# A change to a kernel

A Trainium2 kernel in Tile. Each change is traced through the code before it is run; then its result is given, and at the end why.

## The inputs

From the reference program:

~~~python
D_MODEL = 1024
BATCH = 1
SEQ = 512
DEPTH = 2
CHUNK = 64
MEM_LEN = 256
N_A_LAYERS = DEPTH // 2
N_B_LAYERS = DEPTH - N_A_LAYERS
MEM_HEADS = 4
MEM_HEAD_DIM = 64
MEM_W = MEM_HEADS * MEM_HEAD_DIM
MAIN_W = D_MODEL - MEM_W
CONV_W = MAIN_W
CONV_K = 3
DIFF_HEAD_DIM = 64
DIFF_HEADS = MAIN_W // (2 * DIFF_HEAD_DIM)
DIFF_QK = DIFF_HEADS * DIFF_HEAD_DIM
ROPE_DIM = DIFF_HEAD_DIM // 4
ROPE_THETA = 500000.0
D_FF = 4 * D_MODEL
Q_BLOCK = 128
EPS = 1e-6
SUBLN_EPS = 1e-5
DEPTH_2 = 1
D_MIX = D_MODEL
CONV_CH = D_MIX // 2
CONV_GROUPS = 8
CONV_WIDTH = 31
SB_HEADS = 8
SB_HEAD_DIM = 64
SB_WIDTH = SB_HEADS * SB_HEAD_DIM
D_FF_2 = int(math.ceil((8 * D_MODEL / 3) / 256) * 256)
IN_COLS = 2 * CONV_CH + 3 * SB_WIDTH
_drawn_inputs = setup_inputs
def setup_inputs(seed=0):
    out = dict(first_inputs(seed))
    for name, value in second_inputs(seed + 1).items():
        if name != "x":
            out[name + "_2"] = value
    return out
def setup_inputs(seed=0):
    import zlib
    import numpy as np
    out = dict(_drawn_inputs(seed))
    spreads = {}
    factors = {'norm_mlp': 3.811,
     'b_q_norm': 8.0,
     'b_subln': 45.368,
     'kv_norm': 5.144,
     'k_norm': 8.0,
     'mem_norm': 8.0,
     'mem_q_norm': 8.0,
     'mem_k_norm': 8.0,
     'conv_b_2': 22.424,
     'conv_ln_g_2': 117.511,
     'conv_ln_b_2': 200.0,
     'g_pre_mix_2': 8.0,
     'attn_norm_g_2': 64.0,
     'g_post_mix_2': 31.494,
     'g_pre_ffn_2': 24.734,
     'g_post_ffn_2': 34.996}
    for name, (base, spread) in spreads.items():
        noise = np.random.default_rng([zlib.crc32(name.encode()), seed]).standard_normal(out[name].shape)
        drawn = base * np.exp(spread * noise) if base else spread * noise
        out[name] = __import__('jax').numpy.asarray(drawn.astype(out[name].dtype))
    for name, factor in factors.items():
        out[name] = (out[name] * factor).astype(out[name].dtype)
    return out
~~~

## The kernel

This version passes the check below. Parts that the changes do not touch are left out, as marked.

~~~python
import math
from contextlib import ExitStack
import numpy as np
import concourse.bass as bass
import concourse.tile as tile
from concourse import mybir
F32 = mybir.dt.float32
F32R = mybir.dt.float32r
BF16 = mybir.dt.bfloat16
AF = mybir.ActivationFunctionType
ALU = mybir.AluOpType
AX = mybir.AxisListType
PSUM = bass.MemoryType.PSUM
P = 128
T = 512
D = 1024
KD = D // P
M = 256
# ... lines 19 to 22 left out
CW = 1024
# ... lines 24 to 45 left out
NCST = _n
def shape_constants():
# ... lines 48 to 52 left out
    two = (i[:, None] // 64 == np.arange(2)[None, :]).astype(np.float32)
# ... lines 54 to 69 left out
    ang = (np.arange(T, dtype=np.float32)[:, None] * inv[None, :]).astype(np.float32)
    co, si = np.cos(ang).T, np.sin(ang).T
    put("cos", np.tile(co, (16, 1)))
    put("sin", np.tile(np.concatenate([-si, si]), (8, 1)))
    return {"cst" + k: np.concatenate([c[n] for n, _ in v], axis=1).astype(np.float32) for k, v in CSTS.items()}
# ... lines 75 to 88 stand in the diff
class Token:
    def __init__(self, live, tag):
        self.live, self.tag = live, tag
        live[tag] += 1
    def __del__(self):
        self.live[self.tag] -= 1
class View:
    def __init__(self, ap, token=None):
        self.ap, self.token = ap, token
        self.tensor, self.shape, self.dtype, self.space = ap.tensor, ap.shape, ap.dtype, ap.space
    def __getitem__(self, i):
        return View(self.ap[i], self.token)
    def rearrange(self, *a, **k):
        return View(self.ap.rearrange(*a, **k), self.token)
    def bitcast(self, dt):
        return View(self.ap.bitcast(dt), self.token)
    def spread(self, shape):
        return View(self.ap.unsqueeze(2).to_broadcast(shape), self.token)
# ... lines 107 to 118 left out
        one = sum(x.free_size() == 1 for x in ins) if n > 1 else 0
# ... lines 120 to 123 left out
        two = name in ("tensor_copy", "tensor_scalar") and all(x.space != PSUM for x in [out] + ins)
# ... lines 125 to 145 left out
class Unit:
    def __init__(self, ap, body, gain=None, before=None):
        self.ap, self.body, self.gain, self.before, self.last = ap, body, gain, before, False
class K:
    def __init__(self, ctx, tc, a, out, stage=99):
# ... lines 151 to 153 left out
        self.cp = pool("cp", 1)
        self.wr = pool("wr", 3)
        self.wh = pool("wh", 3)
# ... lines 157 to 167 stand in the diff
        self.phase_stack = None
        ctx.enter_context(tc.manual_schedule())
        self.run(stage)
    def name(self, s):
        self.uid += 1
        return f"{s}_{self.uid}"
    def phase(self, *pools):
        if self.phase_stack is not None:
# ... lines 176 to 196 stand in the diff
        b = View(self.ps.tile([P, n], F32, tag="b", name=self.name(s), padded_shape=[P, T]))
        self.live["b"] += 1
        self.busy[b.tensor.name] = self.bank_free.pop(0)
        return b
    def drop(self, *banks):
        for b in banks:
            self.live["b"] -= 1
            self.bank_free.append(self.busy[b.tensor.name])
# ... lines 205 to 207 left out
    def when(self, *tiles, **tags):
        return tiles, tags
    def free(self, **tags):
        return all(self.live[t] + (min(n, FEW) if self.tight else n) <= CAP[t] for t, n in tags.items())
# ... lines 212 to 271 left out
    def until(self, test, soft=False):
        n = 0
        while not test():
            went, soonest = self.step()
            if not went:
                if soonest < NEVER:
                    self.now = max(self.now, soonest)
                elif soft:
                    return
                elif not self.tight:
                    self.tight = True
                    continue
            self.tight = False
            n += 1
            assert n < 3000, (self.flags, [g.__name__ for g in self.active], len(self.queue), self.live)
    def need(self, *flags):
        self.until(lambda: self.flags.issuperset(flags))
    def written(self, *tiles):
        self.until(lambda: self.at(tiles) < NEVER)
    def flag(self, f):
        self.flags.add(f)
    def add(self, ap, body, gain=None, before=None):
        self.units.append(Unit(ap, body, gain, before))
# ... lines 295 to 319 left out
    def high(self, to, src, scale=None):
        if scale is None:
            self.act.activation(to[0], src, AF.Copy)
        else:
            self.act.activation(to[0], src, AF.Copy, scale=scale)
    def low(self, to, src, scale=None):
        if scale is None:
            self.dve.tensor_sub(to[1], src, to[0].bitcast(F32))
        else:
            self.dve.scalar_tensor_tensor(to[1], src, scale, to[0].bitcast(F32), op0=ALU.mult, op1=ALU.subtract)
    def split(self, to, src, scale=None):
        self.high(to, src, scale)
        self.low(to, src, scale)
    def split_later(self, to, src, scale=None, f=None):
# ... lines 334 to 351 left out
    def cut(self, c):
        raw, gain = self.raw[c], self.units[c].gain
# ... lines 354 to 369 left out
    def mm3(self, ps, w, x, first, last, **kw):
        mm = self.pe.matmul
        mm(ps, w[0], x[0], start=first, stop=False, **kw)
        mm(ps, w[0], x[1], start=False, stop=False, **kw)
        mm(ps, w[1], x[0], start=False, stop=last, **kw)
    def gemm(self, ap, xs, evac, gain=None, need=(), room=0):
        def body(w):
            x = xs()
            k = len(x)
            self.until(lambda: self.free(b=1))
            ps = self.bank()
            for i in range(k):
                sl = slice(i * P, (i + 1) * P)
                self.written(*x[i])
                self.mm3(ps, (w[0][:, sl], w[1][:, sl]), x[i], i == 0, i == k - 1)
                if i % SLICE == SLICE - 1 or i == k - 1:
                    yield
            self.need(*need)
            self.until(lambda: self.free(u=room), soft=True)
# ... lines 389 to 414 stand in the diff
                    self.need(*need)
# ... lines 416 to 421 stand in the diff
        r0, a, b = t(n, "r0")[:rows], t(n, "ra")[:rows], t(n, "rb")[:rows]
        self.act.activation(a, m, AF.Ln, bias=self.eps[eps][:rows] if eps else 0.0)
        self.act.activation(r0, a, AF.Exp, scale=-0.5)
        self.act.activation(a, r0, AF.Square, scale=math.sqrt(0.5))
        yield self.when(a)
        self.dve.scalar_tensor_tensor(b, m, float(eps), a, op0=ALU.add, op1=ALU.mult)
        self.dve.scalar_tensor_tensor(dst, b, -1.5, r0, op0=ALU.add, op1=ALU.mult)
    def mul_neg(self, dst, src, nr):
        self.dve.scalar_tensor_tensor(dst, src, -1.0, nr, op0=ALU.mult, op1=ALU.mult)
    def sum_begin(self):
        self.acc, self.nsq = None, 0
    def sum_add(self, src):
        sq = self.tmp(s="sq")
# ... lines 435 to 442 left out
    def norm_end(self, f, heads=False, tokens=False):
        mm = self.pe.matmul
        acc, last = self.acc, self.last
        yield self.when(acc, last, b=RESERVE + 1 + tokens)
# ... lines 447 to 449 left out
        if tokens:
            mt = self.bank(4, "mt")
            for i in range(4):
                sl = slice(i * P, (i + 1) * P)
# ... lines 454 to 484 left out
    def norm_input(self, src, gain=None):
# ... lines 486 to 489 left out
    def run(self, stage):
# ... lines 491 to 501 left out
        self.tr = cp.tile([P, 4], F32, name="tr")
        self.ebt = View(cp.tile([P, 4], F32, name="ebt"))
        self.cst = cp.tile([P, NCST], F32, name="cst")
# ... lines 505 to 531 left out
        t = self.fp["cst"].tile([P, n], F32, name="cst" + which)
# ... lines 533 to 545 left out
    def plan_mem(self, first):
        nc, a = self.nc, self.a
        st = {"m": {}, "mn": []}
        def start():
            gains = self.v("mem_norm")
            for d in range(KD):
# ... lines 552 to 555 left out
                sq = self.tmp(M, "msq")
# ... lines 557 to 572 left out
        def evac(ps):
            mr = self.cp.tile([P, 2], F32, name="mr")
            self.until(lambda: self.free(b=1))
            pr = self.bank(2, "mms")
            for i in range(2):
                self.pe.matmul(pr[:, i:i + 1], st["acc"][:, i * P:(i + 1) * P], self.onesd[:, 0:1], start=True, stop=True)
            self.mem = [([self.pair(M, "kT") for _ in range(2)], [self.pair(M, "v") for _ in range(2)]) for _ in range(2)]
            def rest():
                yield self.when(pr)
                yield from self.neg_rstd(mr, pr, EPS, 2)
                self.drop(pr)
                for l in range(2):
                    for i in range(2):
                        self.spawn(self.mem_keys(l, i, ps[2 * l + i], mr, self.mem[l][0], self.mem[l][1][i]))
            st.clear()
            self.spawn(rest())
        for d in range(KD):
            def body(w, d=d):
                if d == 0:
                    self.until(lambda: self.free(b=4))
                    st["ps"] = [self.bank(s="mkv") for _ in range(4)]
                self.until(lambda: len(st["mn"]) > d)
                x = st["mn"][d]
                for l in range(2):
                    lc = slice(l * T, (l + 1) * T)
                    for i in range(2):
                        sl = slice(i * P, (i + 1) * P)
                        self.mm3(st["ps"][2 * l + i], (x[0][:, sl], x[1][:, sl]), (w[0][:, lc], w[1][:, lc]), d == 0, d == KD - 1)
                    yield
                if d == KD - 1:
                    evac(st["ps"])
            self.add(a["w_mem"][d], body, before=load(d))
    def mem_keys(self, l, i, ps, mr, kT, v):
# ... lines 606 to 609 left out
        sq = self.tmp(M, "ksq")
# ... lines 611 to 620 left out
        yield self.when(kn, b=RESERVE + 1)
        pt = self.bank(M, "kt")
# ... lines 623 to 625 left out
        sl = slice(i * P, (i + 1) * P)
# ... lines 627 to 630 left out
    def gained(self, st, key, ps, gain):
        vg, sq = self.tmp(s="vg"), self.tmp(s="hsq")
        self.act.activation(vg, ps, AF.Copy, scale=gain)
# ... lines 634 to 638 left out
        for n, key in enumerate(keys):
# ... lines 640 to 648 left out
        for n, key in enumerate(keys):
# ... lines 650 to 653 left out
        yield self.when(sq, b=RESERVE + 1)
# ... lines 655 to 674 left out
    def k_norm(self, st, out, f):
# ... lines 676 to 683 left out
        yield from self.neg_rstd(r, m, 0, rows=4)
# ... lines 685 to 690 left out
        for u in range(2):
# ... lines 692 to 697 left out
            w = st.pop(f"rk{u}")
            self.mul_neg(w, w, b)
            self.drop(b)
            k = out[f"k{u}"] = self.pair(s="k")
            self.split_later(k, w)
            del w
        del rh
        yield self.when(*out["k0"], *out["k1"])
        self.flag(f)
    def mem_item(self, t, i, l, qd, st, E, f):
# ... lines 708 to 732 stand in the diff
        for b in range(2):
            sl = slice(b * M, (b + 1) * M)
            self.dve.tensor_scalar(e[:, sl], e[:, sl], rs[:, b:b + 1], None, op0=ALU.mult)
        yield self.when(e, b=RESERVE + 1)
        pt = self.bank(s="ptr")
# ... lines 738 to 764 stand in the diff
            self.mem[l] = None
    def mem_queries(self, l, E):
        qd = {}
        def queries(t):
            def evac(ps):
                r = qd[f"r{t}"] = View(self.kp.tile([P, 8, 2], F32, tag="rq", name=self.name("rq")))
                own = {}
                self.gained(own, "q", ps, self.v(f"mem_q{l}"))
                self.spawn(self.q_norm(own.pop("sq"), r, 0))
                self.spawn(self.half(own, "q", qd, f"m{t}", f"qm{l}{t}"))
                E[6 + t] = self.pair(s="mo")
                st = {}
                for i in range(4):
                    self.later(self.mem_item(t, i, l, qd, st, E[6 + t], f"mo{l}{t}"), f"qm{l}{t}", f"mem{l}0", f"mem{l}1")
            return evac
        return [queries(t) for t in range(2)]
    def plan_a(self):
        nc, a, w = self.nc, self.a, self.a["a_w_in"]
        E = {}
        xs = lambda: self.xn
        st = [{} for _ in range(6)]
# ... lines 786 to 791 left out
        def eh(i):
            def f(ps):
# ... lines 794 to 796 left out
                y = st[i]["y"] = self.tmp(s="y")
                self.act.activation(y, u, AF.Copy, scale=cw[:, 2:3])
                for n in (1, 2):
                    self.dve.scalar_tensor_tensor(y[:, n:], u[:, :T - n], cw[:, 2 - n:3 - n], y[:, n:], op0=ALU.mult, op1=ALU.add)
                self.mul_neg(y, y, self.nr)
            return f
        def eb(i):
            def f(ps):
                y = st[i].pop("y")
                self.dve.tensor_mul(y, ps, y)
                E[i] = self.pair(s="E")
                self.split(E[i], y)
            return f
# ... lines 810 to 816 stand in the diff
                    self.sum_begin()
                    self.spawn(inputs())
                for d in ((0,), (1,), (2, 3), (4, 5), (6, 7))[c]:
                    self.x[d] = self.tmp(s="x")
                    nc.sync.dma_start(self.x[d].ap, a["xT"][d * P:(d + 1) * P])
                    self.came(self.x[d], T)
            return f
        def rest():
            nc.sync.dma_start(self.vec[:, NFIRST:], a["vec"][:, NFIRST:])
            nc.sync.dma_start(self.cst, a["cst"])
            self.came(self.cst, NCST + NVEC)
        def inputs():
            for d in range(KD):
# ... lines 830 to 836 left out
        for c in range(5):
            def body(wt, c=c):
# ... lines 839 to 841 left out
                for k in range(wt[0].shape[1] // T):
# ... lines 843 to 846 left out
                    for i in range(4):
                        wc = slice(k * T + i * P, k * T + (i + 1) * P)
# ... lines 849 to 865 left out
        def evac(d):
            def f(ps):
                if d == 0:
                    self.sum_begin()
                    self.xnext = []
                self.dve.tensor_add(self.x[d], self.x[d], ps)
                self.xnext.append(self.norm_input(self.x[d], self.v("norm_mlp0")[:, d:d + 1]))
                if d == KD - 1:
                    E.clear()
                    self.xn, self.xnext = self.xnext, None
                    self.spawn(self.norm_end("nm0"))
            return f
# ... lines 878 to 882 left out
    def plan_mlp(self, l, gain, f, **kw):
        nc, a = self.nc, self.a
        us = {}
        def up(c, i):
            def evac(ps):
                t = self.tmp(s="u")
                self.mul_neg(t, ps, self.nr)
                self.dve.scalar_tensor_tensor(t, t, 0.0, t, op0=ALU.max, op1=ALU.mult)
                us[c, i] = self.pair(s="us")
                self.split(us[c, i], t)
            return evac
        def down(c, d):
            def evac(ps):
                self.dve.tensor_add(self.x[d], self.x[d], ps)
                if d == KD - 1:
                    for i in range(8):
                        del us[c, i]
                if c < 3:
                    return
                if d == 0:
                    self.sum_begin()
                    self.xnext = []
                self.xnext.append(self.norm_input(self.x[d], None if gain is None else gain[:, d:d + 1]))
                self.store(d)
                if d == KD - 1:
                    self.xn, self.xnext = self.xnext, None
                    self.spawn(self.norm_end(f, **kw))
            return evac
        for c in range(4):
            for i in range(8):
                self.gemm(a[f"w_up{l}"][8 * c + i], lambda: self.xn, up(c, i), need=(f"nm{l}",))
            if c == 3:
                self.last_use()
            for d in range(KD):
                self.gemm(a[f"w_down{l}"][8 * c + d], lambda c=c: [us[c, i] for i in range(8)], down(c, d))
    def plan_b(self):
        nc, a = self.nc, self.a
        gkv, gq = self.v("kv_norm"), self.v("norm_mix1")
        xs = lambda: self.xn
        qk = [{} for _ in range(3)]
        E, V, tab = {}, {}, {}
# ... lines 924 to 930 stand in the diff
            self.rmask = self.const(self.fp["cst"], "rmask", BF16, tab["rmask"])
            self.cmask = self.const(self.fp["cst"], "cmask", BF16, tab["cmask"])
            lp = self.v("b_lam")
            pr = self.tmp(P, "lp")
# ... lines 935 to 937 left out
            self.dve.tensor_reduce(ls, pr.rearrange("p (i d) -> p i d", i=2), axis=AX.X, op=ALU.add)
# ... lines 939 to 942 left out
            self.dve.tensor_scalar(self.coef[:, 1:2], self.coef[:, 1:2], -LAM_INIT, None, op0=ALU.add)
            self.gsub = self.cp.tile([P, 1], F32, name="gsub")
            self.dve.tensor_scalar(self.gsub, self.v("b_subln"), 1.0 - LAM_INIT, None, op0=ALU.mult)
        def kq(i):
            st = {}
            def keys(ps):
                begin()
                for t in range(2):
                    self.gained(st, f"k{t}", ps[t], self.v("k_norm"))
                    self.drop(ps[t])
                self.spawn(self.rope(st, tab, ("k0", "k1", "q0", "q1")))
                self.spawn(self.k_norm(st, qk[i], f"k{i}"))
            def queries(ps):
                r = qk[i]["r"] = View(self.kp.tile([P, 8, 2], F32, tag="rq", name=self.name("rq")))
                for t in range(2):
                    self.gained(st, f"q{t}", ps[t], self.v("b_q_norm"))
                    self.drop(ps[t])
                    self.spawn(self.q_norm(st.pop(f"sq{t}"), r, t))
                    self.spawn(self.half(st, f"rq{t}", qk[i], f"q{t}", f"q{t}{i}"))
                for b in range(2):
                    s = {}
# ... lines 964 to 979 stand in the diff
            cols = P if k == 6 else CW // k
            for c in range(D // cols):
                def body(wt, c=c):
                    ahead = range(c * cols // P, min(KD, (c + 2) * cols // P))
                    if self.free(u=len(ahead) + 2 * ROOM):
                        for d in ahead:
                            self.fetch(d)
                    self.need(*flags)
                    for d in ahead:
                        self.fetch(d)
                    e = [E[2 * i + b] for i in tiles for b in range(2)]
                    for f in range(cols // P):
# ... lines 992 to 1004 left out
                        else:
# ... lines 1006 to 1009 left out
                            if d == KD - 1:
                                self.xn, self.xnext = self.xnext, None
                                self.spawn(self.norm_end("nm1"))
                    if c == D // cols - 1:
                        for i in tiles:
                            del E[2 * i], E[2 * i + 1]
                self.add(w[c], body)
        n = 0
        uses = [seq for seq in B_ORDER if seq[0] != "wo"]
# ... lines 1019 to 1028 stand in the diff
                    begin()
# ... lines 1030 to 1036 stand in the diff
            if seq is uses[-1]:
                self.last_use()
    def diff_item(self, h, b, i, qk, V, st, E):
        rw = slice(64 * b, 64 * b + 64)
        n = (i + 1) * P
# ... lines 1042 to 1051 stand in the diff
            t = [self.bank(2 * M, "dsc")]
            ps = [t[0][:, :n], t[0][:, M:M + n]]
        else:
            ps = t = [self.bank(n, "dsc") for _ in range(2)]
        for m in range(2):
            q, k = qk[f"q{m}"], qk[f"k{m}"]
            self.mm3(ps[m], (q[0][rw, tk], q[1][rw, tk]), (k[0][rw, :n], k[1][rw, :n]), True, False)
            self.pe.matmul(ps[m][:, n - 64:n], self.rmask[rw], self.cmask[rw], start=False, stop=True)
        q = k = None
        qk["n"] = qk.get("n", 0) + 1
        if qk["n"] == 8:
            qk.clear()
# ... lines 1064 to 1070 left out
        yield self.when(nm)
        e = [self.tmp(n, "e") for _ in range(2)]
        for m in range(2):
            self.act.activation(e[m], ps[m], AF.Exp, bias=nm[:, m:m + 1], scale=r2[:, m:m + 1], accum_out=sums[:, m:m + 1])
        self.drop(*t)
# ... lines 1076 to 1079 left out
        self.dve.tensor_scalar(e[0], e[0], rs[:, 0:1], None, op0=ALU.mult)
        self.dve.scalar_tensor_tensor(e[0], e[1], rs[:, 1:2], e[0], op0=ALU.mult, op1=ALU.add)
        yield self.when(e[0], b=RESERVE + 1)
        pt = self.bank(n, "ptr")
# ... lines 1084 to 1110 stand in the diff
        yield self.when(p2)
        nf = self.tmp(s="nf")
        yield from self.neg_rstd(nf, p2, SUBLN_EPS)
        self.drop(p2)
        self.mul_neg(og, og, nf)
        E[h] = self.pair(s="E")
        self.split_later(E[h], og, f=f"E{h}")
    def plan_c(self):
        nc, a, w = self.nc, self.a, self.a["w_in"]
        xs = lambda: self.xn
# ... lines 1121 to 1127 stand in the diff
            self.tri = self.const(self.fp["cst"], "tri", F32R, c["tri"])
            self.nones = self.fp["cst"].tile([P, P], F32R, name="nones")
            self.dve.tensor_scalar(self.nones, self.onesd, -float(D), None, op0=ALU.mult)
            self.identb = self.const(self.fp["cst"], "identb", BF16, self.c("ident"))
            self.mnegb = self.const(self.fp["cst"], "mnegb", BF16, c["mneg"])
        def gate(i):
            def eg(ps):
                if i == 0:
                    begin()
                t = self.tmp(s="gn")
# ... lines 1138 to 1160 left out
        def qkv(i):
            def eq(ps):
                t = self.tmp(s="qt")
                self.dve.scalar_tensor_tensor(t, ps, -0.125, self.nr, op0=ALU.mult, op1=ALU.mult)
                qk[i]["q"] = self.pair(s="q")
                self.split_later(qk[i]["q"], t)
            def ek(ps):
                t = self.tmp(s="kt")
                self.mul_neg(t, ps, self.nr)
                qk[i]["k"] = self.pair(s="k")
                self.split_later(qk[i]["k"], t)
                out = {}
                for b in range(2):
                    st = {"S": {}, "A": {}}
                    for j in (3, 2, 1, 0):
# ... lines 1176 to 1188 stand in the diff
        yt = {}
        def evac(d, ps):
            if d == 0:
                self.sum_begin()
            yt[d] = self.tmp(s="yo")
            self.sum_add(ps)
            self.act.activation(yt[d], ps, AF.Copy, scale=self.v("g_post_mix")[:, d:d + 1])
            if d == KD - 1:
                E.clear()
                self.post_norm(yt, self.v("g_pre_ffn"), "nf", "np")
        st = {}
        for c in range(4):
            def body(wt, c=c):
# ... lines 1202 to 1207 left out
                for k in range(2):
# ... lines 1209 to 1211 left out
                    for i in range(4):
                        wc = slice(k * T + i * P, k * T + (i + 1) * P)
# ... lines 1214 to 1235 left out
    def conv_norm(self, ys, E):
# ... lines 1237 to 1241 left out
        sq = []
# ... lines 1243 to 1252 left out
        nf = self.tmp(s="cnr")
# ... lines 1254 to 1258 left out
        for i in range(4):
            self.act.activation(ys[i], ys[i], AF.Silu, scale=self.v("ln_g")[:, i:i + 1], bias=self.v("ln_b")[:, i:i + 1])
        self.set_table()
        del sq
        for i in range(4):
            E[f"c{i}"] = self.pair(s="ce")
            self.split(E[f"c{i}"], ys.pop(i))
        self.flag("conv")
    def stick_item(self, i, b, j, qk, V, st, out, E):
        skip = dict(skip_group_check=True)
        S, A = st["S"], st["A"]
        q, k = qk["q"], qk["k"]
# ... lines 1271 to 1277 stand in the diff
        q = k = None
        qk["n"] = qk.get("n", 0) + 1
        if qk["n"] == 8:
            qk.clear()
        yield self.when(z)
        e = self.tmp(n, "ez")
        self.act.activation(e, z, AF.Abs)
        self.act.activation(e, e, AF.Exp, scale=-1.0)
        self.act.activation(e, e, AF.Ln, bias=1.0)
# ... lines 1287 to 1293 stand in the diff
        S[j] = s
        s = e = None
        yield self.when(lambda: [x for j2 in range(j, 4) for x in S[j2]] if all(j2 in S for j2 in range(j, 4)) else None, b=0)
        for u in range(2):
            self.pe.matmul(z, self.tri, S[j][u], start=False, stop=False, **skip)
        for j2 in range(j + 1, 4):
            for u in range(2):
                self.pe.matmul(z[:, (j2 - j) * P:], self.nones, S[j2][u], start=False, stop=j2 == 3 and u == 1, **skip)
        if j == 0:
            S.clear()
        yield self.when(z)
# ... lines 1305 to 1311 stand in the diff
        A[j] = al
# ... lines 1313 to 1326 stand in the diff
        sq, og = out["sq"], out["og"]
        self.act.activation(sq[rw], po[rw], AF.Square)
        self.act.activation(og[rw], po[rw], AF.Copy, scale=self.v("attn_g")[rw, i:i + 1])
        self.drop(po)
# ... lines 1331 to 1333 left out
        yield self.when(sq, b=RESERVE + 1)
        p2 = self.bank(s="sms")
        self.pe.matmul(p2, self.c("bd64"), sq, start=True, stop=True)
        yield self.when(p2)
        nf = self.tmp(s="nf")
        yield from self.neg_rstd(nf, p2, EPS)
# ... lines 1340 to 1362 left out
    def plan_swiglu(self):
        nc, a = self.nc, self.a
        xs = lambda: self.xn
        us, g, yt = {}, {}, {}
        def eg(f):
            def evac(ps):
                g[f] = self.tmp(s="g")
                self.mul_neg(g[f], ps, self.nr)
                self.act.activation(g[f], g[f], AF.Silu)
            return evac
        def eu(f):
            def evac(ps):
                t = self.tmp(s="u")
                self.mul_neg(t, ps, self.nr)
                self.dve.tensor_mul(t, t, g.pop(f))
                us[f] = self.pair(s="us")
                self.split(us[f], t)
            return evac
        def first(ps):
# ... lines 1382 to 1385 left out
        def down(c, d, fs):
            def evac(ps):
                if d == KD - 1:
                    for f in fs:
                        del us[f]
                if c == 0:
                    yt[d] = self.tmp(s="f")
                    self.dve.tensor_copy(yt[d], ps)
                    return
                self.dve.tensor_add(yt[d], yt[d], ps)
                if c == 2:
                    if d == 0:
                        self.sum_begin()
                    self.sum_add(yt[d])
                    self.act.activation(yt[d], yt[d], AF.Copy, scale=self.v("g_post_ffn")[:, d:d + 1])
                    if d == KD - 1:
# ... lines 1402 to 1408 stand in the diff
                if f >= 2:
                    self.gemm(a["w_gate"][f - 2], xs, eg(f))
                    self.gemm(a["w_up_2"][f - 2], xs, eu(f))
# ... lines 1412 to 1415 left out
            for d in range(KD):
                self.gemm(a[f"w_down_2{c}"][d], lambda fs=fs: [us[f] for f in fs], down(c, d, fs))
def fm(w, k=8):
    r, c = w.shape
# ... lines 1420 to 1422 left out
def tm(w):
    r, c = w.shape
    k = CW // c
    return np.ascontiguousarray(w.reshape(r // (k * P), k, P, c).transpose(0, 2, 1, 3).reshape(-1, P, CW))
# ... lines 1427 to 1430 left out
def arrays(i):
# ... lines 1432 to 1454 left out
    o = {"vec": v, **shape_constants(), "xT": np.ascontiguousarray(i["x"][0].T), "memT": np.ascontiguousarray(i["mem"][0].T)}
    o["a_w_in"] = fm(i["a_w_in"][0])
    for n, w in (("w_k", i["w_kv"]), ("w_q", i["b_w_q"][0])):
# ... lines 1458 to 1466 stand in the diff
    for n, tiles in enumerate(s[1] for s in B_ORDER if s[0] == "wo"):
        k = 2 * len(tiles)
        cols = P if k == 6 else CW // k
        r = np.concatenate([w[t] for t in tiles]).reshape(k, P, D // cols, cols)
        o[f"w_o1{n}"] = np.ascontiguousarray(r.transpose(2, 1, 0, 3).reshape(-1, P, k * cols))
# ... lines 1472 to 1478 stand in the diff
    g, u, dn = i["w_gate_2"][0], i["w_up_2"][0], i["w_down_2"][0]
    o["w_gu0"] = tm(np.concatenate([g[:, :P], u[:, :P], g[:, P:2 * P], u[:, P:2 * P]], axis=1))
    o["w_gate"] = fm(g[:, 2 * P:])
# ... lines 1482 to 1487 left out
def build(nc, shapes, stage=99):
    args = {n: nc.dram_tensor(f"in_{n}", s, F32, kind="ExternalInput").ap() for n, s in shapes.items()}
    out = nc.dram_tensor("out_0", (D, T), F32, kind="ExternalOutput").ap()
# ... lines 1491 to 1500 left out
~~~

## The check

Each version is built for the chip and then run in the instruction-level simulator with its race detector on. The run must end, and the outputs must be finite and agree with the reference within bounds. A version can fail by a data race, a semaphore race, a deadlock, NaN or inf, wrong values, a read of memory that it has not written, or a refusal by the build. The simulator fills memory that was never written with NaN and refuses most reads of bytes that still belong to an earlier tile. Tile gives a tile its slot at its first write; tiles of one tag take their slots in the order in which the code first writes them, while other ready work may be reordered; a deadlock over slots is found when the kernel is built. The race detector takes semaphore waits and drains, with what follows from them, as order. Queue order serves between TensorE's matmuls and transposes, except in the row-tile case below; on another engine it does not order a compute instruction's write after an earlier compute instruction's read, whatever the distance. It also counts as data races, when nothing orders them, two engines on one PSUM bank and 32-partition quadrant, reads included; two matmuls from different row tiles of one tiling mode into one bank and quadrant; and two Pool instructions in which different Q7 cores both read or both write the same 16 partitions, the cores being counted from each operand's start partition. A wait on an engine's compute instruction covers its earlier compute instructions. Most reads of SBUF or PSUM bytes last written under another tensor's name are refused, padding included.

## Change 1, to the kernel above

~~~diff
--- before.py
+++ after.py
@@ -75,14 +75,14 @@
 SHUF = [8 * (r // 8 ^ 1) + r % 8 for r in range(32)]
 ROT = slice(48, 80)
 HEADS = list(range(16, 64)) + list(range(16)) + list(range(64, 128))
-B_ORDER = (("qm",), ("kq", 0), ("v1",), ("kq", 1), ("v2",), ("kq", 2), ("wo", (3, 0, 1)), ("wo", (2,)))
-C_ORDER = (("g", 0), ("q", 0), ("v",), ("g", 1), ("q", 1), ("g", 2), ("g", 3), ("q", 2), ("q", 3))
-NSLOT = 58
+B_ORDER = (("qm",), ("kq", 0), ("v", 0), ("kq", 1), ("v", 1), ("kq", 2), ("v", 2), ("wo", (3, 0, 1)), ("wo", (2,)))
+C_ORDER = (("g", 0), ("q", 0), ("v", 0), ("g", 1), ("q", 1), ("g", 2), ("g", 3), ("v", 1), ("q", 2), ("q", 3))
+NSLOT = 75
 KORDER = ("e0", "e1", "c0", "c1", "c2", "c3", "e2", "e3")
 KFLAGS = (("Ec0", "Ec1"), ("conv",), (), ("Ec2", "Ec3"))
-INFLIGHT, RESERVE, SLICE, BACK = 6, 2, 2, 600
-ROOM, ROOM2, FEW, UROOM = 8, 4, 5, 14
-CAP = {"u": NSLOT, "pt": 4, "u2": 18, "b": 8}
+INFLIGHT, RESERVE, SLICE, BACK = 6, 1, 2, 600
+ROOM, FEW, UROOM = 9, 6, 12
+CAP = {"u": NSLOT, "b": 8}
 NFIRST = 112
 NEVER = 1e18
 LATE = 200
@@ -157,11 +157,11 @@
         self.sm = pool("sm", 40)
         self.kp = pool("kp", 4)
         self.sp = pool("sp", NSLOT)
-        self.ps = pool("ps", 8, space=PSUM)
+        self.ps = pool("ps", CAP["b"], space=PSUM)
         self.dp = pool("dp", 1, space=bass.MemoryType.DRAM)
         self.units, self.active, self.cond, self.queue, self.flags, self.items, self.first = [], [], {}, [], set(), set(), {}
         self.ready, self.writer, self.busy, self.now, self.dma_t, self.tight = {}, {}, {}, 0.0, 0.0, False
-        self.bank_free = [0.0] * 8
+        self.bank_free = [0.0] * CAP["b"]
         self.live = {x: 0 for x in CAP}
         nc = self.nc
         self.pe, self.act, self.dve = Engine(self, nc.tensor, "pe"), Engine(self, nc.scalar, "act"), Engine(self, nc.vector, "dve")
@@ -176,21 +176,16 @@
             self.phase_stack.close()
         self.phase_stack = ExitStack()
         self.fp = {n: self.phase_stack.enter_context(self.tc.tile_pool(name=n, bufs=b)) for n, b in pools}
-    def tile(self, pool, tag, shape, dt, s, pad=None):
-        t = pool.tile(shape, dt, tag=tag, name=self.name(s), padded_shape=pad or shape)
-        return View(t, Token(self.live, tag))
-    def tile2k(self, shape, dt, s, tag="u"):
+    def tile2k(self, shape, dt, s):
         pad = [P, T] if len(shape) == 2 else [P, 2, T // 2]
-        return self.tile(self.sp if tag == "u" else self.fp[tag], tag, shape, dt, s, pad)
-    def pair(self, n=T, s="s", tag="u"):
+        return View(self.sp.tile(shape, dt, tag="u", name=self.name(s), padded_shape=pad), Token(self.live, "u"))
+    def pair(self, n=T, s="s"):
         if n <= M:
-            t = self.tile2k([P, 2, n], F32R, s, tag)
+            t = self.tile2k([P, 2, n], F32R, s)
             return t[:, 0], t[:, 1]
-        return self.tile2k([P, n], F32R, s + "h", tag), self.tile2k([P, n], F32R, s + "l", tag)
+        return self.tile2k([P, n], F32R, s + "h"), self.tile2k([P, n], F32R, s + "l")
     def tmp(self, n=T, s="t"):
         return self.tile2k([P, n], F32, s)
-    def probs(self):
-        return [self.tile(self.fp["pt"], "pt", [P, 4, T], F32R, "pT") for _ in range(2)]
     def small(self, n, s="sm"):
         return View(self.sm.tile([P, n], F32, tag="sm", name=self.name(s), padded_shape=[P, 16]))
     def bank(self, n=T, s="g"):
@@ -389,26 +384,21 @@
             evac(ps)
             self.drop(ps)
         self.add(ap, body, gain)
-    def gemm_k(self, aps, n, xs, lhs, m, evac, gain=None, need=(), room=0):
+    def gemm_k(self, aps, n, xs, m, evac, gain=None, need=(), room=0):
         st = {"d": 0}
         for c, ap in enumerate(aps):
             def body(w, c=c):
                 x = xs()
                 if c == 0:
                     self.until(lambda: self.free(b=m))
-                    st["ps"] = [self.bank(T if lhs else n, "k") for _ in range(m)]
+                    st["ps"] = [self.bank(s="k") for _ in range(m)]
                 for k in range(ap.shape[1] // n):
                     d = st["d"]
                     st["d"] += 1
                     self.written(*x[d])
                     for i in range(m):
-                        sl = slice(i * P, (i + 1) * P)
-                        if lhs:
-                            wc = slice(k * n + i * P, k * n + (i + 1) * P)
-                            self.mm3(st["ps"][i], (w[0][:, wc], w[1][:, wc]), x[d], d == 0, d == len(x) - 1)
-                        else:
-                            wc = slice(k * n, (k + 1) * n)
-                            self.mm3(st["ps"][i], (x[d][0][:, sl], x[d][1][:, sl]), (w[0][:, wc], w[1][:, wc]), d == 0, d == len(x) - 1)
+                        wc = slice(k * n + i * P, k * n + (i + 1) * P)
+                        self.mm3(st["ps"][i], (w[0][:, wc], w[1][:, wc]), x[d], d == 0, d == len(x) - 1)
                         if i % 2:
                             yield
                 if c == len(aps) - 1:
@@ -416,6 +406,35 @@
                     self.until(lambda: self.free(u=room), soft=True)
                     evac(st.pop("ps"))
             k = ap.shape[1] // n
+            self.add(ap, body, None if gain is None else gain[:, c * k:(c + 1) * k])
+    def gemm_v(self, aps, xs, V, keys, gain=None, need=()):
+        st = {"d": 0}
+        for c, ap in enumerate(aps):
+            def body(w, c=c):
+                x = xs()
+                if c == 0:
+                    self.until(lambda: self.free(b=2))
+                    st["ps"] = [self.bank(s="v") for _ in range(2)]
+                ps = [st["ps"][j // 2][:, j % 2 * M:(j % 2 + 1) * M] for j in range(4)]
+                for k in range(ap.shape[1] // M):
+                    d = st["d"]
+                    st["d"] += 1
+                    self.written(*x[d])
+                    wc = slice(k * M, (k + 1) * M)
+                    for j in range(4):
+                        sl = slice(j * P, (j + 1) * P)
+                        self.mm3(ps[j], (x[d][0][:, sl], x[d][1][:, sl]), (w[0][:, wc], w[1][:, wc]),
+                                 d == 0, d == len(x) - 1, skip_group_check=True)
+                    yield
+                if c == len(aps) - 1:
+                    self.need(*need)
+                    for j in range(4):
+                        v = self.pair(M, "v")
+                        self.split(v, ps[j], self.tr[:, j:j + 1])
+                        for n, key in enumerate(keys):
+                            V[key, j] = (v[0][:, n * P:(n + 1) * P], v[1][:, n * P:(n + 1) * P])
+                    self.drop(*st.pop("ps"))
+            k = ap.shape[1] // M
             self.add(ap, body, None if gain is None else gain[:, c * k:(c + 1) * k])
     def neg_rstd(self, dst, m, eps, n=T, rows=P):
         t = self.tmp if n > 16 else self.small
@@ -708,25 +727,22 @@
         kT, vv = self.mem[l]
         q, r = qd[f"m{t}"], qd[f"r{t}"]
         tk = slice(i * P, (i + 1) * P)
-        yield self.when(q[0], q[1], r, *kT[t], *(x for v in vv for x in v), b=RESERVE + 2, u=ROOM, pt=0 if "pT" in st else 2)
-        if i == 0:
-            st["pT"] = self.probs()
-        pT = st["pT"]
-        ps = [self.bank(M, "msc") for _ in range(2)]
+        yield self.when(q[0], q[1], r, *kT[t], *(x for v in vv for x in v), b=RESERVE + 1, u=ROOM)
+        pb = self.bank(2 * M, "msc")
+        ps = [pb[:, :M], pb[:, M:]]
         nm, sums = self.small(2, "nm"), self.small(2, "ssum")
         for b in range(2):
             rw = slice(64 * b, 64 * b + 64)
             self.mm3(ps[b], (q[0][rw, tk], q[1][rw, tk]), (kT[t][0][rw], kT[t][1][rw]), True, True)
-        yield self.when(*ps)
-        for b in range(2):
-            self.dve.tensor_reduce(nm[:, b:b + 1], ps[b], axis=AX.X, op=ALU.max, negate=True)
+        yield self.when(pb)
+        self.dve.tensor_reduce(nm, pb.rearrange("p (b k) -> p b k", b=2), axis=AX.X, op=ALU.max, negate=True)
         r2 = r[:, 2 * i:2 * i + 2, 0]
         self.dve.tensor_mul(nm, nm, r2)
         yield self.when(nm)
         e = self.tmp(s="e")
         for b in range(2):
             self.act.activation(e[:, b * M:(b + 1) * M], ps[b], AF.Exp, bias=nm[:, b:b + 1], scale=r2[:, b:b + 1], accum_out=sums[:, b:b + 1])
-        self.drop(*ps)
+        self.drop(pb)
         yield self.when(e, sums)
         rs = self.small(2, "rs")
         self.dve.reciprocal(rs, sums)
@@ -738,27 +754,29 @@
         for j in range(4):
             self.pe.transpose(pt[:, j * P:(j + 1) * P], e[:, j * P:(j + 1) * P], self.c("ident"))
         yield self.when(pt)
-        to = [x[:, :, tk] for x in pT]
-        src = pt.rearrange("p (j q) -> p j q", j=4)
-        self.high(to, src)
+        del e
+        pT = self.pair(s="pT")
+        self.high(pT, pt)
         yield self.when(pT[0])
-        self.low(to, src)
+        self.low(pT, pt)
         self.drop(pt)
+        yield self.when(*pT, b=RESERVE + 1)
+        pb = self.bank(M, "mpv")
+        po = [pb[:, :P], pb[:, P:]]
+        hc = slice(t * P, (t + 1) * P)
+        for b in range(2):
+            for m in range(2):
+                j = slice((2 * b + m) * P, (2 * b + m + 1) * P)
+                self.mm3(po[b], (vv[m][0][:, hc], vv[m][1][:, hc]), (pT[0][:, j], pT[1][:, j]), m == 0, m == 1)
+        del pT
+        yield self.when(pb)
+        for b in range(2):
+            rw = slice(64 * b, 64 * b + 64)
+            self.split((E[0][rw, tk], E[1][rw, tk]), po[b][rw])
+        self.drop(pb)
         st["n"] = st.get("n", 0) + 1
         if st["n"] < 4:
             return
-        yield self.when(*pT, b=RESERVE + 2)
-        po = [self.bank(s="mpv") for _ in range(2)]
-        hc = slice(t * P, (t + 1) * P)
-        for b in range(2):
-            for m in range(2):
-                j = 2 * b + m
-                self.mm3(po[b], (vv[m][0][:, hc], vv[m][1][:, hc]), (pT[0][:, j], pT[1][:, j]), m == 0, m == 1)
-        yield self.when(*po)
-        for b in range(2):
-            rw = slice(64 * b, 64 * b + 64)
-            self.split((E[0][rw], E[1][rw]), po[b][rw])
-        self.drop(*po)
         self.flag(f)
         del qd[f"m{t}"]
         if len(qd) == 2:
@@ -810,7 +828,6 @@
         def load(c):
             def f():
                 if c == 0:
-                    self.phase(("pt", 4))
                     nc.sync.dma_start(self.vec[:, :NFIRST], a["vec"][:, :NFIRST])
                     self.came(self.vec, NFIRST)
                     self.xn = []
@@ -924,7 +941,7 @@
         def begin():
             if tab:
                 return
-            self.phase(("pt", 4), ("cst", 1))
+            self.phase(("cst", 1))
             tab.update(self.consts("B"))
             for t in tab.values():
                 self.came(t, 400)
@@ -964,16 +981,7 @@
                     for j in range(4):
                         self.later(self.diff_item(2 * i + b, b, j, qk[i], V, s, E), f"k{i}", f"q0{i}", f"q1{i}")
             for w, evac, gain in ((a[f"w_k{i}"], keys, gkv), (a[f"w_q{i}"], queries, gq)):
-                self.gemm_k([w[c] for c in range(2)], M, xs, True, 2, evac, gain, need=("nB",), room=UROOM)
-        def values(w, n, h0):
-            def evac(ps):
-                for j in range(4):
-                    v = self.pair(n, "v")
-                    self.split(v, ps[j], self.tr[:, j:j + 1])
-                    self.drop(ps[j])
-                    for h in range(n // P):
-                        V[h0 + h, j] = (v[0][:, h * P:(h + 1) * P], v[1][:, h * P:(h + 1) * P])
-            self.gemm_k([w[c] for c in range(KD * n // CW)], n, xs, False, 4, evac, gkv, need=("nBt",))
+                self.gemm_k([w[c] for c in range(2)], M, xs, 2, evac, gain, need=("nB",), room=UROOM)
         def wo(w, tiles, last):
             flags = [f"E{2 * i + b}" if i < 3 else f"mo1{b}" for i in tiles for b in range(2)]
             k = 2 * len(tiles)
@@ -1019,10 +1027,9 @@
         for seq in B_ORDER:
             if seq[0] == "kq":
                 kq(seq[1])
-            elif seq[0] == "v1":
-                values(a["w_kv_v1"], T, 0)
-            elif seq[0] == "v2":
-                values(a["w_kv_v2"], M, 4)
+            elif seq[0] == "v":
+                w = a[f"w_v{seq[1]}"]
+                self.gemm_v([w[c] for c in range(2)], xs, V, (2 * seq[1], 2 * seq[1] + 1), gkv, need=("nBt",))
             elif seq[0] == "qm":
                 qm = self.mem_queries(1, E)
                 def queries(ps):
@@ -1030,7 +1037,7 @@
                     for t in range(2):
                         qm[t](ps[t])
                         self.drop(ps[t])
-                self.gemm_k([a["w_qm"][c] for c in range(2)], M, xs, True, 2, queries, gq, need=("nB",), room=UROOM)
+                self.gemm_k([a["w_qm"][c] for c in range(2)], M, xs, 2, queries, gq, need=("nB",), room=UROOM)
             else:
                 wo(a[f"w_o1{n}"], seq[1], seq is B_ORDER[-1])
                 n += 1
@@ -1042,10 +1049,7 @@
         tk = slice(i * P, n)
         one = n <= M
         yield self.when(*(x for m in range(2) for s in "qk" for x in qk[f"{s}{m}"]), qk["r"], b=RESERVE + (1 if one else 2),
-                        u=ROOM, pt=2 * (i == 0))
-        if i == 0:
-            st["pT"] = self.probs()
-        pT = st["pT"]
+                        u=ROOM)
         nm, sums = self.small(2, "nm"), self.small(2, "ssum")
         r2 = qk["r"][:, 2 * i + b, :]
         if one:
@@ -1084,27 +1088,33 @@
         for j in range(i + 1):
             self.pe.transpose(pt[:, j * P:(j + 1) * P], e[0][:, j * P:(j + 1) * P], self.c("ident"))
         yield self.when(pt)
-        to = [x[:, :i + 1, tk] for x in pT]
-        src = pt.rearrange("p (j q) -> p j q", j=i + 1)
-        self.high(to, src)
+        del e
+        pT = self.pair(n, "pT")
+        self.high(pT, pt)
         yield self.when(pT[0])
-        self.low(to, src)
+        self.low(pT, pt)
         self.drop(pt)
+        yield self.when(*pT, lambda: [x for j in range(i + 1) for x in V[h, j]] if (h, 3) in V else None, b=RESERVE + 1)
+        po = self.bank(P, "dpv")
+        for j in range(i + 1):
+            sl = slice(j * P, (j + 1) * P)
+            self.mm3(po, V[h, j], (pT[0][:, sl], pT[1][:, sl]), j == 0, j == i)
+        del pT
         st["n"] = st.get("n", 0) + 1
-        if st["n"] < 4:
+        if st["n"] == 4:
+            for j in range(4):
+                del V[h, j]
+        yield self.when(po)
+        if "sq" not in st:
+            st["sq"], st["og"], st["done"] = self.tmp(s="dsq"), self.tmp(s="og"), 0
+        self.act.activation(st["sq"][:, tk], po, AF.Square)
+        self.act.activation(st["og"][:, tk], po, AF.Copy, scale=self.gsub)
+        self.drop(po)
+        st["done"] += 1
+        if st["done"] < 4:
             return
-        yield self.when(*pT, lambda: [x for j in range(4) for x in V[h, j]] if (h, 3) in V else None, b=RESERVE + 1)
-        po = self.bank(s="dpv")
-        for j in range(4):
-            sl = slice(j * P, T)
-            self.mm3(po[:, sl], V.pop((h, j)), (pT[0][:, j, sl], pT[1][:, j, sl]), j == 0, j == 3)
+        sq, og = st["sq"], st["og"]
         st.clear()
-        del pT, e, to
-        yield self.when(po)
-        sq, og = self.tmp(s="dsq"), self.tmp(s="og")
-        self.act.activation(sq, po, AF.Square)
-        self.act.activation(og, po, AF.Copy, scale=self.gsub)
-        self.drop(po)
         yield self.when(sq, b=RESERVE + 1)
         p2 = self.bank(s="dms")
         self.pe.matmul(p2, self.onesh, sq, start=True, stop=True)
@@ -1121,7 +1131,7 @@
         ys, E, V, qk = {}, {}, {}, [{} for _ in range(4)]
         self.cdone = 0
         def begin():
-            self.phase(("cst", 1), ("u2", CAP["u2"]))
+            self.phase(("cst", 1))
             c = self.consts("C")
             for t in c.values():
                 self.came(t, 256)
@@ -1176,13 +1186,9 @@
                         self.later(self.stick_item(i, b, j, qk[i], V, st, out, E))
             self.gemm(w[8 + i], xs, eq, need=("nC",))
             self.gemm(w[12 + i], xs, ek)
-        def values():
-            def evac(ps):
-                for j in range(4):
-                    V[j] = self.pair(s="v")
-                    self.split(V[j], ps[j], self.tr[:, j:j + 1])
-                    self.drop(ps[j])
-            self.gemm_k([a["w_in_v"][c] for c in range(4)], T, xs, False, 4, evac, need=("nCt",))
+        def values(n):
+            w = a[f"w_in_v{n}"]
+            self.gemm_v([w[c] for c in range(2)], xs, V, (2 * n, 2 * n + 1), need=("nCt",))
         for seq in C_ORDER:
             {"g": gate, "q": qkv, "v": values}[seq[0]](*seq[1:])
         self.last_use()
@@ -1271,7 +1277,7 @@
         rw = slice(64 * b, 64 * b + 64)
         n = T - j * P
         sl = slice(j * P, (j + 1) * P)
-        yield self.when(*q, *k, b=RESERVE + 1, u=ROOM, u2=ROOM2)
+        yield self.when(*q, *k, b=RESERVE + 1, u=ROOM)
         z = self.bank(n, "z")
         self.mm3(z, (k[0][rw, sl], k[1][rw, sl]), (q[0][rw, j * P:], q[1][rw, j * P:]), True, False, **skip)
         self.pe.matmul(z[:, :P], self.identb, self.mnegb, start=False, stop=False, **skip)
@@ -1287,7 +1293,7 @@
         yield self.when(e)
         self.dve.scalar_tensor_tensor(e, z, 0.0, e, op0=ALU.max, op1=ALU.add)
         yield self.when(e)
-        s = self.pair(n, "S", "u2")
+        s = self.pair(n, "S")
         self.high(s, e)
         yield self.when(s[0])
         self.low(s, e)
@@ -1305,7 +1311,7 @@
         e = self.tmp(n, "az")
         self.act.activation(e, z, AF.Exp)
         self.drop(z)
-        al = self.pair(n, "A", "u2")
+        al = self.pair(n, "A")
         self.high(al, e)
         yield self.when(al[0])
         self.low(al, e)
@@ -1313,14 +1319,14 @@
         if j > 0:
             return
         al = e = None
-        yield self.when(lambda: [x for j2 in range(4) for x in A[j2] + V[j2]] if len(A) == 4 and 3 in V else None, b=RESERVE + 1)
+        yield self.when(lambda: [x for j2 in range(4) for x in A[j2] + V[i, j2]] if len(A) == 4 and (i, 3) in V else None, b=RESERVE + 1)
         po = self.bank(s="spv")
-        hc = slice(i * P, (i + 1) * P)
         for j2 in range(4):
-            self.mm3(po[:, j2 * P:], (V[j2][0][:, hc], V[j2][1][:, hc]), A.pop(j2), j2 == 0, j2 == 3)
-        V["n"] = V.get("n", 0) + 1
-        if V["n"] == 8:
-            V.clear()
+            self.mm3(po[:, j2 * P:], V[i, j2], A.pop(j2), j2 == 0, j2 == 3)
+        V["n", i] = V.get(("n", i), 0) + 1
+        if V["n", i] == 2:
+            for j2 in range(4):
+                del V[i, j2]
         yield self.when(po)
         if "sq" not in out:
             out["sq"], out["og"], out["n"] = self.tmp(s="ssq"), self.tmp(s="sog"), 0
@@ -1402,7 +1408,7 @@
                         self.set_table()
                         self.post_norm(yt, None, None, "ne")
             return evac
-        self.gemm_k([a["w_gu0"][c] for c in range(4)], T, xs, True, 4, first, need=("nf",))
+        self.gemm_k([a["w_gu0"][c] for c in range(4)], T, xs, 4, first, need=("nf",))
         f0 = 0
         for c, kf in enumerate((8, 8, 6)):
             for f in range(f0, f0 + kf):
@@ -1458,9 +1464,11 @@
         w = w[:, :768].reshape(D, 2, 3, P)[..., HEADS].transpose(0, 2, 1, 3)
         for t in range(3):
             o[f"{n}{t}"] = tm(w[:, t].reshape(D, 2 * P))
+    for t in range(3):
+        o[f"w_v{t}"] = tm(i["w_kv"][:, 768 + M * t:768 + M * t + M])
+    for t in range(2):
+        o[f"w_in_v{t}"] = tm(i["w_in_2"][0][:, 2048 + M * t:2048 + M * t + M])
     o["w_qm"] = tm(i["b_w_q"][0][:, 768:])
-    o["w_kv_v1"] = tm(i["w_kv"][:, 768:1280])
-    o["w_kv_v2"] = tm(i["w_kv"][:, 1280:])
     o["w_mem"] = tm(np.concatenate([i["w_mem_kv"][0], i["w_mem_kv"][1]], axis=1))
     o["w_o0"] = fm(np.concatenate([i["w_o"][0][768:], i["w_o"][0][:768]]))
     w = i["w_o"][1].reshape(4, 2 * P, D)
@@ -1472,7 +1480,6 @@
     w = i["a_w_in"][0]
     o["w_a0"] = tm(np.concatenate([w[:, 18 * P:], w[:, 6 * P:7 * P], w[:, 12 * P:13 * P]], axis=1))
     o["w_in"] = fm(i["w_in_2"][0][:, :2048])
-    o["w_in_v"] = tm(i["w_in_2"][0][:, 2048:])
     w = i["w_out_2"][0].reshape(8, P, D)
     w = np.concatenate([w[int(k[1]) + 4 * (k[0] == "e")] for k in KORDER])
     o["w_out_k"], o["w_out"] = tm(np.ascontiguousarray(w[:, :T])), fm(w[:, T:])
~~~

### Trace

1. The diff in its order.
- Constants: `B_ORDER` and `C_ORDER` split the value projections into `("v", n)`. `NSLOT` goes 58 to 75, `RESERVE` 2 to 1, and `CAP` loses `pt` and `u2`.
- `ps` and `bank_free` take `CAP["b"]`, still 8.
- Helpers: `tile` and `probs` go, and pairs come only from tag `u`.
- `gemm_k` loses its `lhs` argument and keeps only the weight-stationary form.
- `gemm_v` is new: four token tiles of 256 columns in two PSUM banks.
- `mem_item`: both heads' scores go into one bank, then one reduce, one pT pair per item, and PV per item into one bank.
- Phases: the `pt` and `u2` pools go.
- `plan_b` uses `gemm_v` with `w_v0..2`.
- `diff_item`: PV per query block into a bank of 128 columns, with sq and og filled slice by slice.
- `plan_c`, `stick_item`: V is keyed `(i, j)`, and S and A come from tag `u`.
- `gemm_k` call in swiglu; host arrays `w_v{t}` and `w_in_v{t}` replace three others.

2. Space. A `u` slot is 512 × 4 = 2048 B, so `sp` grows from 118784 to 153600 B. The `pt` pool held 4 × 4 × 512 × 4 = 32768 B in phases A and B, and `u2` held 18 × 2048 = 36864 B in phase C. A and B therefore go from 151552 to 153600 B, up 2 KiB; C falls from 155648 to 153600 B, beside `cst` in each of B and C. The constant pools' lengths are left out, so the total cannot be formed. The growth is small.

3. Host layout. `tm` on [1024, 256] gives k = 4 and two slabs of [128, 1024]. In `gemm_v`, `ap.shape[1] // M` = 4, so d runs 0..3 in slab 0 and 4..7 in slab 1, and `gain[:, c * k:(c + 1) * k]` takes columns 0:4 and then 4:8. Columns 768 + 256t belong to heads 2t and 2t+1, matching keys `(2 * seq[1], 2 * seq[1] + 1)`. For C, columns 2048 + 256n hold pairs 2n and 2n+1, which is the old `hc` for i. Indices close.

4. `mem_item`, scores. Does packing two heads into one bank keep the matmuls legal together? `pb = self.bank(2 * M, "msc")` is one bank of 512 fp32, and `ps = [pb[:, :M], pb[:, M:]]`. The loop has `rw = slice(64 * b, 64 * b + 64)` and `self.mm3(ps[b], (q[0][rw, tk], q[1][rw, tk]), (kT[t][0][rw], kT[t][1][rw]), True, True)`.
- b = 0: three matmuls, both operands on partitions 0..63, contraction 64, so row tile 0. The output is 128 partitions, columns 0:256.
- b = 1: three matmuls, operands on partitions 64..127, so row tile 64. The output is the same 128 partitions, columns 256:512 of the same 2 KiB bank.
Before the change each b had its own bank from `[self.bank(M, "msc") for _ in range(2)]`.

5. Does anything order the third matmul of b = 0 before the first of b = 1? Between them stands no yield and no other engine's instruction; the next wait is `yield self.when(pb)`, after all six, and it steers the issue order only. The column ranges are disjoint, so there is no data dependence either, and between two TensorE instructions there would be queue order only. The Trainium skill's page on PSUM states that two TensorE writes from different row tiles of one tiling mode into one bank and quadrant raise the collision, even though matmuls issue and complete in program order. The check counts exactly this pair as a data race, and its queue-order allowance excludes row tiles. Both groups use 64-row tiles, one tiling mode, and all four quadrants coincide. The suspicion follows through to a race, on every schedule, at the first memory item of layer 0.

6. Comparison with `diff_item`. Its `one` branch also puts two score tiles in one bank, but both m use `q[0][rw, tk]` with the same `rw = slice(64 * b, ...)`: one row tile, so queue order serves. That packing differs from the one in step 4 and does not excuse it.

7. Remaining lines of `mem_item`. In the score bank, group 1's start clears group 0's written-bits, but group 0 has already ended and its data stays. The reduce over `pb.rearrange("p (b k) -> p b k", b=2)` gives [P, 2], and one PSUM input on VectorE is legal. In "mpv", po[0] finishes at m = 1 before po[1] starts; all 128 rows contract, so there is no row-tile question. E rows `rw` and columns `tk` over i = 0..3 and b = 0, 1 cover the whole pair before `self.flag(f)`. These close.

8. `gemm_v`, accumulation. `ps[j]` is half j % 2 of bank j // 2. The order is d outer, j inner, with start = `d == 0`.
- d = 0, j = 0: start clears bank 0's bits; columns 0:256 are written and bits set.
- d = 0, j = 1: start at columns 256:512 clears the bits of the whole of bank 0 again, columns 0:256 included; the data stays.
- d = 1, j = 0: start False onto clear bits, so `w[0]·x[0]`, the high-part product, overwrites the d = 0 sum. The two low-part products then add.
- d = 1, j = 1: its bits are set, so it accumulates properly.
- d = 2..7: both halves accumulate; j = 0 ends with the sum over d = 1..7 only.
Bank 1 does the same to j = 2. The page on PSUM says that a second `first_mm` in an open bank makes the first group's next matmul overwrite, with no error. `skip_group_check=True` does not remove the effect. Token tiles 0 and 2 of V lose one eighth of their contraction in phases B and C: wrong values, certain.

9. `diff_item`. The bank "dpv" holds one group, j = 0..i, with start at j = 0. For i = 0 there is one mm3 with start and stop. The readiness lambda needs `(h, 3) in V`, and V is deleted only when `st["n"] == 4`, after the fourth item's matmuls. Slices `tk` of sq and og cover 0:512 once `done` is 4, and only then are they read. Closes.

10. `stick_item`. V for pair i is deleted after the second b; `("n", i)` cannot collide with `(i, j)`. Slots from `u` are now shared by S and A; the scheduler lines that keep slots in order are largely left out, so a stall is not established.

11. Weighing. Two faults are certain. The row-tile collision of step 5 is met in the first half, on the memory attention of layer 0, and is reported by the race detector. The lost partial sums of step 8 arise only from phase B on, and show only when the outputs are compared. The forecast is a data race on the score bank of `mem_item`, with wrong values behind it.

Verdict before the run: it fails with a data race (chance of passing: 2 in 100).

### Result

The version failed with a data race.

~~~text
PsumBankConflict: PSUM bank conflict (core 0): PE WRITE(msc_204_900) and the earlier PE WRITE(msc_204_900) both use PSUM bank 0, partitions 0-31, and nothing orders them: the earlier instruction is PE instruction #331 and engine PE is only synchronized with PE instructions through #294. PSUM collision: two Tensor Engine matmuls from different row tiles (stationary operands at SBUF partitions 0 and 64, tiling mode 64x128) write the same PSUM bank quadrant (partitions 0-127 and 0-127) without ordering. The PE array runs different row tiles of one tiling mode concurrently; on trn2 this is NRT error 1004 (PSUM_COLLISION) at 4 or more fp32 columns per matmul and silently wrong sums at 1-2 columns.
Prior Instruction I-905 :  PE Matmult out=[dt.float32@msc_204_900_set:[[512, 128], [1, 256]]] in=[dt.float32r@kT_135_623_set:[[512, 64], [1, 256]], dt.float32r@ql_97_439_set:[[512, 64], [1, 128]]] start_tensor_calc=False stop_tensor_calc=True tile_size=(64, 128) tile_position=(0, 0) 
Current Instruction I-906 :  PE Matmult out=[dt.float32@msc_204_900_set+256:[[512, 128], [1, 256]]] in=[dt.float32r@kT_135_623_set+32768:[[512, 64], [1, 256]], dt.float32r@qh_96_438_set+32768:[[512, 64], [1, 128]]] start_tensor_calc=True stop_tensor_calc=False tile_size=(64, 128) tile_position=(64, 0) 
~~~

## Trying a fix

Steps 4 and 5 found it: I-905 ends head 0's scores at row tile 0, I-906 starts head 1's at row tile 64, both in msc_204_900. Each head needs its own bank. Step 8's lost sums need one start per bank in `gemm_v`.

~~~diff
--- before.py
+++ after.py
@@ -425,5 +425,5 @@
                         sl = slice(j * P, (j + 1) * P)
                         self.mm3(ps[j], (x[d][0][:, sl], x[d][1][:, sl]), (w[0][:, wc], w[1][:, wc]),
-                                 d == 0, d == len(x) - 1, skip_group_check=True)
+                                 d == 0 and j % 2 == 0, d == len(x) - 1, skip_group_check=True)
                     yield
                 if c == len(aps) - 1:
@@ -728,13 +728,13 @@
         q, r = qd[f"m{t}"], qd[f"r{t}"]
         tk = slice(i * P, (i + 1) * P)
-        yield self.when(q[0], q[1], r, *kT[t], *(x for v in vv for x in v), b=RESERVE + 1, u=ROOM)
-        pb = self.bank(2 * M, "msc")
-        ps = [pb[:, :M], pb[:, M:]]
+        yield self.when(q[0], q[1], r, *kT[t], *(x for v in vv for x in v), b=RESERVE + 2, u=ROOM)
+        ps = [self.bank(M, "msc") for _ in range(2)]
         nm, sums = self.small(2, "nm"), self.small(2, "ssum")
         for b in range(2):
             rw = slice(64 * b, 64 * b + 64)
             self.mm3(ps[b], (q[0][rw, tk], q[1][rw, tk]), (kT[t][0][rw], kT[t][1][rw]), True, True)
-        yield self.when(pb)
-        self.dve.tensor_reduce(nm, pb.rearrange("p (b k) -> p b k", b=2), axis=AX.X, op=ALU.max, negate=True)
+        yield self.when(*ps)
+        for b in range(2):
+            self.dve.tensor_reduce(nm[:, b:b + 1], ps[b], axis=AX.X, op=ALU.max, negate=True)
         r2 = r[:, 2 * i:2 * i + 2, 0]
         self.dve.tensor_mul(nm, nm, r2)
@@ -743,5 +743,5 @@
         for b in range(2):
             self.act.activation(e[:, b * M:(b + 1) * M], ps[b], AF.Exp, bias=nm[:, b:b + 1], scale=r2[:, b:b + 1], accum_out=sums[:, b:b + 1])
-        self.drop(pb)
+        self.drop(*ps)
         yield self.when(e, sums)
         rs = self.small(2, "rs")
~~~

The two row tiles now write different banks. In `gemm_v` the even half's start clears its bank; the odd half's first matmul then overwrites on clear bits, and later ones add, so all eight slabs count. A memory item asks for `RESERVE + 2`, three of eight banks, as the longer `diff_item` blocks do. What remains is a stall over the 75 shared `u` slots, now holding S and A; the scheduler is largely left out. Chance of passing: 82 in 100.

The patched version passed the check.

The run confirms that the patched version ends, without a race, within the value bounds; it was not run on a chip. The patch cures the fault: each row tile gets its own bank, with no added wait between the heads. It gives up the score packing and the single reduce; PV stays packed. The `gemm_v` hunk was not tested alone. The forecast's "all eight slabs" is wrong: two slabs hold eight contraction blocks.

## Why change 1 failed

The deciding rule is in the message and in the Trainium skill's PSUM page: two row tiles of one tiling mode may not write one bank and quadrant unordered, disjoint columns included.

Before the change, `ps = [self.bank(M, "msc") for _ in range(2)]` protected these matmuls, since two live tiles never share a bank.

A chip would be harmed: the page gives measured error 1004 at 4 or more fp32 columns per matmul, and these have 256.

The trace in hindsight. Steps 4 and 5 reached the cause properly: the pair named there is the pair reported. The slot sums of step 2 (153600 B, 151552 B, 155648 B) recount correctly.

Step 5's "first memory item of layer 0" rests on left-out call sites; the message does not name the layer. Step 7's "group 0 has already ended" holds in program order only: the message says that different row tiles run concurrently, so that line does not close for the score bank. Step 8's second fault holds by the skill's zero-region rule, but no run shows its wrong values: the first run stopped earlier, and the patched version already starts once per bank. Since the patched version passed with `NSLOT` and `RESERVE` as the change set them, the stall doubt of step 10 and the space doubt of step 2 close for it.

To carry over. When a change packs two matmul outputs into one PSUM bank, compare the start partitions of their contraction operands: if these lie in different row tiles of one tiling mode and the outputs share a 32-partition quadrant, queue order does not serve: give each its own bank, or put a wait between them. If accumulations on disjoint columns interleave in one bank and quadrant, let only the first matmul issued there carry a start, or zero the region first and use no start.
